# A change to a kernel

A Trainium2 kernel in raw Bass. Each change is traced through the code before it is run; then its result is given, and at the end why.

## The inputs

From the reference program:

~~~python
D_MODEL = 1024
BATCH = 1
SEQ = 512
DEPTH = 2
CHUNK = 64
N_MIXERS = 2
HEAD_SIZE = 64
N_HEADS = D_MODEL // HEAD_SIZE
D_FF = 4 * D_MODEL
CONV_WIDTH = 3
D_DECAY_LORA = 64
D_AAA_LORA = 64
D_MV_LORA = 32
D_GATE_LORA = 160
N_CONV_LAYERS = (DEPTH + 1) // 2
N_RWKV_LAYERS = DEPTH // 2
N_VRES = max(N_RWKV_LAYERS - 1, 0)
N_MOD = 6
NORM_EPS = 1e-6
GN_EPS = 64e-5
N_A_LAYERS = DEPTH // 2
N_B_LAYERS = DEPTH - N_A_LAYERS
GDN_HEADS = 8
GDN_DK = 128
GDN_DV = 128
GDN_KDIM = GDN_HEADS * GDN_DK
GDN_VDIM = GDN_HEADS * GDN_DV
QKV_DIM = 2 * GDN_KDIM + GDN_VDIM
GDN_PROJ_DIM = QKV_DIM + GDN_VDIM + 2 * GDN_HEADS
CONV_WIDTH_2 = 4
SB_HEADS = 8
SB_DH = D_MODEL // SB_HEADS
SB_DIM = SB_HEADS * SB_DH
Q_BLOCK = 128
D_FF_2 = -(-8 * D_MODEL // (3 * 256)) * 256
EPS = 1e-6
_drawn_inputs = setup_inputs
def setup_inputs(seed=0):
    out = dict(first_inputs(seed))
    for name, value in second_inputs(seed + 1).items():
        if name != "x":
            out[name + "_2"] = value
    return out
def setup_inputs(seed=0):
    import zlib
    import numpy as np
    out = dict(_drawn_inputs(seed))
    spreads = {}
    factors = {'rw_w1': 8.0,
     'rw_w2': 8.0,
     'rw_a0': 7.363,
     'rw_a1': 7.137,
     'rw_a2': 7.176,
     'rw_k_k': 2.97,
     'rw_ln_w': 7.011,
     'rw_ln_b': 8.0,
     'attn_norm_2': 5.245,
     'ffn_norm_2': 5.213,
     'gdn_o_gain_2': 8.0,
     'kv_norm_2': 24.507,
     'k_gain_2': 24.186,
     'sb_q_gain_2': 23.656}
    for name, (base, spread) in spreads.items():
        noise = np.random.default_rng([zlib.crc32(name.encode()), seed]).standard_normal(out[name].shape)
        drawn = base * np.exp(spread * noise) if base else spread * noise
        out[name] = __import__('jax').numpy.asarray(drawn.astype(out[name].dtype))
    for name, factor in factors.items():
        out[name] = (out[name] * factor).astype(out[name].dtype)
    return out
~~~

## The kernel

This version passes the check below. Parts that the changes do not touch are left out, as marked.

~~~python
from contextlib import ExitStack
import numpy as np
import concourse.bass as bass
from concourse import mybir
from concourse.alu_op_type import AluOpType as ALU
F32 = mybir.dt.float32
F32R = mybir.dt.float32r
ACT = mybir.ActivationFunctionType
P = 128
T = 512
KT = 8
D = 1024
COLS = {}
def _cols():
    at = 0
    for name, n in [("c", 8), ("norm_g", 32), ("final_g", 8), ("ada_b", 96), ("conv_w", 24), ("mu", 48),
                    ("w0", 8), ("a0", 8), ("k_k", 8), ("k_a", 8), ("r_k", 8), ("ln_w", 8), ("ln_b", 8),
                    ("attn_norm", 16), ("ffn_norm", 16), ("kv_norm", 8), ("gconv", 96),
                    ("o_gain", 1), ("k_gain", 1), ("q_gain", 1), ("a_log", 1), ("dt_bias", 1)]:
        COLS[name] = (at, n)
        at += n
    return at
NCOL = _cols()
TAB = {}
NMAIN = 7 * P + 66
# ... lines 26 to 29 left out
    def put(name, a):
        TAB[name] = (sum(x.shape[1] for x in parts), a.shape[1])
        parts.append(np.ascontiguousarray(np.broadcast_to(a, (P, a.shape[1])), dtype=np.float32))
# ... lines 33 to 46 left out
NTAB = tables().shape[1]
STREAM = {
# ... lines 49 to 55 left out
    def add(name, a, b):
        out.extend((name, i) for i in range(a, b))
    def mlp(layer):
        for g in range(2):
            add("m1", 16 * layer + 8 * g, 16 * layer + 8 * g + 8)
            add("m2", 16 * layer + 8 * g, 16 * layer + 8 * g + 8)
    def ffn(layer):
        for g in range(2):
            add("gu", 22 * layer + 11 * g, 22 * layer + 11 * g + 11)
            add("dn", 16 * layer + 8 * g, 16 * layer + 8 * g + 8)
# ... lines 66 to 85 left out
    def __init__(self, eng, fn, waits):
        self.eng, self.fn, self.waits = eng, fn, waits
        self.used, self.val, self.quiet = False, 0, False
class Dma:
    def __init__(self, sem, val):
        self.sem, self.val = sem, val
class Queues:
    def __init__(self, nc, ctx):
        self.nc = nc
        self.q = {e: [] for e in ("pe", "act", "dve", "pool", "sp")}
        self.sem = {e: ctx.enter_context(nc.semaphore("s_" + e)) for e in ("pe", "act", "dve", "pool")}
        self.ctx = ctx
        self.stores = []
    def add(self, eng, fn, waits):
        flat = []
        def walk(w):
            if w is None:
                return
            if isinstance(w, (list, tuple)):
                for x in w:
                    walk(x)
            else:
                flat.append(w)
                if isinstance(w, Op):
                    w.used = True
# ... lines 111 to 114 left out
    def pe(self, fn, *w):
        return self.add("pe", fn, w)
    def act(self, fn, *w):
        return self.add("act", fn, w)
    def dve(self, fn, *w):
        return self.add("dve", fn, w)
    def pool(self, fn, *w):
        return self.add("pool", fn, w)
    def dma(self, eng, dst, src, sem, count, *w):
        self.add(eng, lambda e: e.dma_start(dst, src).then_inc(sem, 16), w)
        return Dma(sem, 16 * (count + 1))
    def last(self, *engs):
        out = []
        for e in engs:
            ops = [op for op in self.q[e][-2:] if not op.quiet]
            out.extend(ops[-1:])
        return out
    def table(self, name):
        self.add("act", lambda e: e.preload_act_table_set(name), ()).quiet = True
# ... lines 134 to 148 left out
    def number(self):
        for ops in self.q.values():
            n = 0
            for op in ops:
                if op.used:
                    n += 1
                    op.val = n
class Banks:
    def __init__(self, tiles):
        self.tiles, self.free, self.n, self.held = tiles, [None] * len(tiles), 0, set()
    def get(self, hold=False):
        while self.n % len(self.tiles) in self.held:
            self.n += 1
        i = self.n % len(self.tiles)
        self.n += 1
        if hold:
            self.held.add(i)
        return i, self.tiles[i], self.free[i]
    def done(self, i, *ops):
        self.free[i] = list(ops)
        self.held.discard(i)
def build(nc, x, cols, tab, w, lo2, out, stop=None, dbg=None):
    ctx = ExitStack()
    with ctx:
        Q = Queues(nc, ctx)
        at = [16512]
        def place(name, shape, dt, off=None):
            size = 4 * int(np.prod(shape[1:]))
            if off is None:
                off = at[0]
                at[0] += (size + 31) // 32 * 32
            return nc.alloc_sbuf_tensor_at(name, shape, dt, offset=off)
        X = place("X", [P, KT, T], F32)
        hh_at = at[0]
        HH = place("HH", [P, KT, T], F32R)
        HL = place("HL", [P, KT, T], F32R)
        w_at = at[0]
        st_at = at[0]
        ST = place("ST", [P, 3, 2048], F32)
        WH = place("WH", [P, 3, 2048], F32R)
        WL = place("WL", [P, 3, 2048], F32R)
        ar_at = at[0]
        at[0] += 67648
        GH = place("GH", [P, 16, T], F32R, ar_at)
        GL = place("GL", [P, 16, T], F32R, ar_at + 32768)
        CC = place("CC", [P, NCOL], F32)
        TB = place("TB", [P, NMAIN], F32)
        MOD = place("MOD", [P, 96], F32)
        ADA = place("ADA", [P, 2, 512], F32)
        EX = place("EX", [P, 512], F32)
        RST = place("RST", [P, T], F32)
        ACC = place("ACC", [P, T], F32)
        TMP = place("TMP", [P, 2, T], F32)
        SM = place("SM", [P, 64], F32)
        assert at[0] <= 229368, at[0]
        def col(name, i=0):
            a, n = COLS[name]
            assert i < n
            return CC[:, a + i:a + i + 1]
        EPS = {1e-6: 0, 64e-5: 1}
        def eps_col(v):
            a, _ = TAB["eps"]
            return TB[:, a + EPS[v]:a + EPS[v] + 1]
        def tb(name, rows=slice(0, P)):
            a, n = TAB[name]
            return TB[rows, a:a + n]
        PS = [ctx.enter_context(nc.psum_tensor(f"ps{i}", [P, 512], F32)) for i in range(8)]
# ... lines 216 to 218 left out
        def semaphore(name):
            sem[name] = ctx.enter_context(nc.semaphore(name))
            return sem[name]
        s_x, s_cols, s_tab = semaphore("s_x"), semaphore("s_cols"), semaphore("s_tab")
        s_st = [semaphore(f"s_st{i}") for i in range(3)]
        s_ad = [semaphore(f"s_ad{i}") for i in range(8)]
        s_lo = semaphore("s_lo")
        s_out = semaphore("s_out")
        sched = order()
        class Weights:
            def __init__(self):
                self.loads, self.entries = 0, 0
                self.landed, self.read, self.split, self.used = {}, {}, {}, {}
                self.chunk, self.where = [], []
                for pos, (name, _) in enumerate(sched):
                    self.where.append(len(self.chunk))
                    if name != "ada":
                        self.chunk.append(pos)
                self.limit, self.fence = len(sched), []
                self.turns = [0, 0, 0]
            def shape(self, j):
                name, i = sched[self.chunk[j]]
                return STREAM[name]
            def load(self):
                pos = self.loads
                self.loads += 1
                s = pos % 3
                name, i = sched[pos]
                n, kt, c = STREAM[name]
                src = w[name][i]
                self.landed[pos] = Q.dma("sp", ST[:, s, 0:kt * c], src, s_st[s], self.turns[s],
                                         self.read.get(pos - 3), self.fence)
                self.turns[s] += 1
# ... lines 252 to 273 left out
            def cut(self, j):
                while j not in self.split and self.entries < min(len(sched), self.limit):
                    self.entry()
            def take(self, j):
                A.reduce()
                self.cut(j + 2)
                s = j % 3
                _, kt, c = self.shape(j)
                def view(W):
                    return W[:, s, 0:kt * c].rearrange("p (k c) -> p k c", k=kt)
                return view(WH), view(WL), self.split[j]
        W = Weights()
        turn = [0]
        h_free = [None]
        def next_chunk():
            turn[0] += 1
            return turn[0] - 1
# ... lines 291 to 295 left out
            def __init__(self):
                self.pending, self.cols = [], {}
                self.acc, self.used = [None, None], [None, None]
# ... lines 299 to 327 left out
            def reduce(self):
                for b, acc, ready, d in self.pending:
                    self.used[d] = self.columns(b, acc, ready)
                self.pending = []
            def need(self, layer, which):
                last = 48 * layer + 8 * which + 7
                while last not in self.cols:
                    self.reduce()
                    if last not in self.cols:
                        W.entry()
                return self.cols[last]
# ... lines 339 to 358 left out
        A = Ada()
        def modcol(layer, which, k):
            a = 48 * layer + 8 * which + k
            return MOD[:, a:a + 1]
        tmp_free = [None, None]
        tmp_n = [0]
        def tmp():
            i = tmp_n[0] % 2
            tmp_n[0] += 1
            return i, TMP[:, i, :], tmp_free[i]
        rms_state = {"acc": None, "acc_free": None, "rst_free": None}
        def square_add(k, ready):
            i, t, free = tmp()
            if k == 0:
                o = Q.act(lambda e: e.activation(ACC[:, :], X[:, k, :], ACT.Square), ready,
                          rms_state["acc_free"])
                rms_state["acc"] = o
                return
            o = Q.act(lambda e: e.activation(t, X[:, k, :], ACT.Square), ready, free)
            o = Q.pool(lambda e: e.tensor_tensor(ACC[:, :], ACC[:, :], t, ALU.add), o, rms_state["acc"])
            tmp_free[i] = o
            rms_state["acc"] = o
        def rsqrt(dst, t, ps, o, scale, eps, *free):
            Q.table("natural_log_exp_and_others")
            n = dst.shape[0]
            a = Q.act(lambda e, ps=ps: e.activation(dst, ps, ACT.Ln, scale=scale, bias=eps_col(eps)[0:n]), o, free)
            a = Q.act(lambda e: e.activation(dst, dst, ACT.Exp, scale=-0.5), a)
            b = Q.act(lambda e: e.activation(t, dst, ACT.Square), a)
            r = Q.dve(lambda e, ps=ps: e.scalar_tensor_tensor(out=t, in0=ps, scalar=eps / scale, in1=t, op0=ALU.add,
                                                       op1=ALU.mult), b)
            b = Q.dve(lambda e: e.tensor_scalar(t, t, -0.5 * scale, 1.5, ALU.mult, ALU.add), r)
            return r, Q.dve(lambda e: e.tensor_tensor(dst, dst, t, ALU.mult), b)
        def rsqrt_parts(dst, t, ps, o, scale, eps, *free):
            Q.table("natural_log_exp_and_others")
            n = dst.shape[0]
            a = Q.act(lambda e, ps=ps: e.activation(dst, ps, ACT.Ln, scale=scale, bias=eps_col(eps)[0:n]), o, free)
            a = Q.act(lambda e: e.activation(dst, dst, ACT.Exp, scale=-0.5), a)
            b = Q.act(lambda e: e.activation(t, dst, ACT.Square), a)
            def rest():
                r = Q.dve(lambda e, ps=ps: e.scalar_tensor_tensor(out=t, in0=ps, scalar=eps / scale, in1=t,
                                                           op0=ALU.add, op1=ALU.mult), b)
                c = Q.dve(lambda e: e.tensor_scalar(t, t, -0.5 * scale, 1.5, ALU.mult, ALU.add), r)
                return r, Q.dve(lambda e: e.tensor_tensor(dst, dst, t, ALU.mult), c)
            return rest
        def rms():
            i, ps, free = sml.get()
            m = Q.pe(lambda e, ps=ps: e.matmul(ps[:, :], tb("ones"), ACC[:, :], start=True, stop=True),
                     rms_state["acc"], free, d_tab)
            rms_state["acc_free"] = m
            n, t, tf = tmp()
            r, o = rsqrt(RST[:, :], t, ps[:, :], m, 1.0 / D, 1e-6, rms_state["rst_free"], tf)
            sml.done(i, r)
            tmp_free[n] = o
            return o
        def split_into(H, L, src, ready, free, bias=0.0):
            h = Q.act(lambda e: e.activation(H, src, ACT.Identity, bias=bias), ready, free)
            if isinstance(bias, float):
                lo = Q.dve(lambda e: e.tensor_tensor(L, src, H.bitcast(F32), ALU.subtract), h)
            else:
                lo = Q.dve(lambda e: e.scalar_tensor_tensor(out=L, in0=src, scalar=bias, in1=H.bitcast(F32),
                                                            op0=ALU.add, op1=ALU.subtract), h)
            return [h, lo]
        gain = {}
        def mod_gain(name, gname, g0, layer, which):
            o = A.need(layer, which)
            s = 8 + 8 * (len(gain) % 4)
            a = 48 * layer + 8 * which
            g = COLS[gname][0] + g0
            o = Q.dve(lambda e: e.scalar_tensor_tensor(out=SM[:, s:s + 8], in0=MOD[:, a:a + 8], scalar=1.0,
                                                       in1=CC[:, g:g + 8], op0=ALU.add, op1=ALU.mult),
                      o, d_cols)
            gain[name] = s
            return lambda k: SM[:, s + k:s + k + 1], o
# ... lines 432 to 462 left out
            def consume(m, ps, o):
                if gcol is None:
                    r = Q.dve(lambda e, ps=ps: e.tensor_tensor(X[:, m, :], X[:, m, :], ps[:, :], ALU.add), o)
                else:
                    r = Q.dve(lambda e, ps=ps: e.scalar_tensor_tensor(out=X[:, m, :], in0=ps[:, :], scalar=gcol(m),
                                                               in1=X[:, m, :], op0=ALU.mult, op1=ALU.add),
                              o, gready)
                x_ready[m] = r
                if squares:
                    square_add(m, r)
                return [r]
            return consume
        x_ready = [d_x] * KT
        def finish():
            o = x_ready
            Q.dma("sp", out, X[:, :, :], s_out, 0, o)
# ... lines 479 to 486 left out
                def hidden(m, ps, o):
                    i, t, free = tmp()
                    r = Q.act(lambda e, ps=ps: e.activation(t, ps[:, :], ACT.Relu), o, free)
                    s = Q.act(lambda e: e.activation(t, t, ACT.Square), r)
                    h = split_into(GH[:, m, :], GL[:, m, :], t, s, g_free[m])
                    tmp_free[i] = h
                    gready[m] = h
                    return [r]
# ... lines 495 to 498 left out
        def conv_mixer():
# ... lines 500 to 509 left out
            U = place("U", [P, 2, T + 2], F32, ar_at + 32768 + 16384)
            CV = place("CV", [P, 2, T], F32, ar_at + 32768 + 16384 + 8192)
# ... lines 512 to 615 left out
        def interleave(*gens):
            gens = list(gens)
            while gens:
                gens = [g for g in gens if next(g, gens) is not gens]
        def rwkv_mixer():
            NE = float(np.exp(-0.5))
            A.need(1, 5)
            GBT = EX
            rstd = rms()
            gc, gr = mod_gain("rwkv", "norm_g", 16, 1, 1)
            HT = place("HT", [P, KT, T + 1], F32, ar_at)
            base = ar_at + 16448
            RR = place("RR", [P, KT, T], F32, base)
            KK = place("KK", [P, KT, T], F32, base + 16384)
            VV = place("VV", [P, KT, T], F32, base + 32768)
            XX = place("XX", [P, 512], F32, base + 49152)
# ... lines 632 to 658 left out
            def lora(j, jobs, ready):
                wh, wl, cut = W.take(j)
                for c0, r0, fn, dst in jobs:
                    i, ps, free = big.get()
                    for k in range(KT):
                        for part, (a, b) in enumerate(((wh, HH), (wh, HL), (wl, HH))):
                            o = Q.pe(lambda e, a=a, b=b, k=k, c0=c0, part=part, ps=ps: e.matmul(
                                ps[:, :], a[:, k, c0:c0 + P], b[:, k, :], start=(k == 0 and part == 0),
                                stop=(k == KT - 1 and part == 2)), free, cut, ready[k])
                    r1 = P if r0 != 0 or dst is not WA else 64
                    r = Q.act(lambda e, r0=r0, r1=r1, ps=ps, fn=fn, dst=dst: e.activation(
                        dst[r0:r1, :], ps[r0:r1, :], fn), o)
                    big.done(i, r)
                W.used[j] = o
                h_free[0] = o
                return r
            WA, GA, GB = ADA[:, 0, :], ADA[:, 1, :], GBT[:, :]
# ... lines 676 to 679 left out
            W.limit = sched.index(("wo", 0))
            for dst, n in ((RR, 0), (KK, 2), (VV, 3)):
                def keep(m, ps, o, dst=dst):
                    return [Q.act(lambda e, ps=ps: e.activation(dst[:, m, :], ps[:, :], ACT.Copy), o)]
                h_free[0] = dense(4, HH, HL, mix(n), keep)
            fence = Q.last("pe", "act", "dve", "pool")
            at_ = [w_at]
            def scratch(name, shape):
                a = at_[0]
                at_[0] += 4 * int(np.prod(shape[1:]))
                return place(name, shape, F32, a)
            LO2 = scratch("LO2", [P, 3, D])
            TB2 = scratch("TB2", [P, 8, P])
            BK = scratch("BK", [P, 8, P])
            AR = scratch("AR", [P, 2, 8, P])
            GT = scratch("GT", [P, 2, 2, 8, P])
            BT = scratch("BT", [P, 2, 2, 8, 64])
            VS = scratch("VS", [P, 2, 2, 8, 64])
            LT = scratch("LT", [P, 8, P])
            TN = scratch("TN", [P, 8, P])
            UN = scratch("UN", [P, 8, P])
            assert at_[0] <= ar_at
            TT = place("TT", [P, 2, 8, P], F32, ar_at)
            TE = place("TE", [P, 4, T], F32, ar_at + 8192)
            SS = XX[:, 0:128]
            SE = XX[:, 128:256]
            X1 = XX[:, 256:320]
            EC = XX[:, 320:336].rearrange("p (b c) -> p b c", b=2)
# ... lines 708 to 711 left out
            def tb2(name):
                return TB2[:, (TAB[name][0] - NMAIN) // P, :]
            zx = Q.pool(lambda e: e.memset(XX[:, :], 0.0), fence)
            T1, T2, T3, T5, T6, T0 = TE[:, 0, :], TE[:, 1, :], TE[:, 2, :], TE[:, 3, :], RST[:, :], ACC[:, :]
            F1, F2 = TMP[:, 0, :], TMP[:, 1, :]
            prep_b, inv_b = Banks(PS[0:4]), Banks(PS[4:6])
            PY, PC = PS[6], PS[7]
            state = {}
            first = [fence]
            tprev = {"bk": None, "lt": None, "elem": fence}
            hready = [None] * KT
            def h64(ap):
                return ap.rearrange("p (c t) -> p c t", t=64)
            def prep(m):
                b = m % 2
                st = state[m] = {}
                old = state.get(m - 2, {}).get("done")
                ms = slice(m * P, m * P + P)
                el = tprev["elem"]
                i, ps, free = prep_b.get()
                o = Q.pe(lambda e, ps=ps: e.matmul(ps[:, :], LO2[0:64, 0, ms], WA[0:64, :], start=True, stop=True),
                         d_lo, free, fence, wa)
                sg = Q.act(lambda e, ps=ps: e.activation(T0, ps[:, :], ACT.Sigmoid, bias=col("w0", m)), o, el)
                prep_b.done(i, sg)
                i, ps, free = prep_b.get()
                o = Q.pe(lambda e, ps=ps: e.matmul(ps[:, :], LO2[64:128, 0, ms], WA[64:128, :], start=True,
                                            stop=True), d_lo, free)
                ao = Q.act(lambda e, ps=ps: e.activation(T5, ps[:, :], ACT.Sigmoid, bias=col("a0", m)), o, el)
                prep_b.done(i, ao)
                kko = Q.dve(lambda e: e.tensor_scalar(T6, KK[:, m, :], col("k_k", m), None, ALU.mult), el)
                yield
                for c in range(8):
                    cs = slice(64 * c, 64 * c + 64)
                    so = Q.dve(lambda e, cs=cs: e.tensor_tensor_scan(T1[:, cs], tb("ones")[:, 0:64], T0[:, cs],
                                                                     0.0, ALU.mult, ALU.add), sg, el)
                yield
                cp = Q.dve(lambda e: e.tensor_tensor(T0, T1, T0, ALU.subtract), so)
                ep = Q.act(lambda e: e.activation(T2, T1, ACT.Exp, scale=-NE), so)
                em = Q.act(lambda e: e.activation(T3, T1, ACT.Exp, scale=NE), so)
                e0 = Q.act(lambda e: e.activation(T0, T0, ACT.Exp, scale=-NE), cp)
                sq = Q.act(lambda e: e.activation(T1, T6, ACT.Square), kko, cp, em)
                yield
                i, ps, free = prep_b.get()
                o = Q.pe(lambda e, ps=ps: e.matmul(ps[:, :], tb("bones"), T1, start=True, stop=True), sq, free)
                nr = Q.act(lambda e, ps=ps: e.activation(T1, ps[:, :], ACT.Sqrt), o)
                prep_b.done(i, nr)
                yield
                o = Q.dve(lambda e: e.tensor_scalar(T1, T1, 1e-12, None, ALU.max), nr)
                o = Q.dve(lambda e: e.reciprocal(T1, T1), o)
                yield
                kn = Q.dve(lambda e: e.tensor_tensor(T6, T6, T1, ALU.mult), o)
                o = Q.dve(lambda e: e.tensor_scalar(T1, T5, 1.0, col("k_a", m), ALU.subtract, ALU.mult), ao,
                          kn)
                k2 = Q.dve(lambda e: e.scalar_tensor_tensor(out=KK[:, m, :], in0=T1, scalar=1.0,
                                                            in1=KK[:, m, :], op0=ALU.add, op1=ALU.mult), o)
                yield
                aa = Q.dve(lambda e: e.scalar_tensor_tensor(out=AR[:, b, :, 0:64], in0=h64(T6), scalar=-1.0,
                                                            in1=h64(T0), op0=ALU.mult, op1=ALU.mult),
                           kn, e0, old)
                rr = Q.dve(lambda e: e.tensor_tensor(AR[:, b, :, 64:128], h64(RR[:, m, :]), h64(T2),
                                                     ALU.mult), ep, old)
                ec = Q.act(lambda e: e.activation(EC[:, b, :], h64(T2)[:, :, 63], ACT.Copy), ep, old, zx)
                yield
                o = Q.dve(lambda e: e.tensor_tensor(T5, T5, T6, ALU.mult), aa)
                for hh in range(2):
                    rows = slice(64 * hh, 64 * hh + 64)
                    ba, ka = (0, 64) if hh == 0 else (64, 0)
                    b1 = Q.dve(lambda e, rows=rows, ba=ba: e.tensor_tensor(
                        BK[rows, :, ba:ba + 64], h64(T5[rows]), h64(T3[rows]), ALU.mult), o, em, tprev["bk"])
                    b2 = Q.dve(lambda e, rows=rows, ka=ka: e.tensor_tensor(
                        BK[rows, :, ka:ka + 64], h64(KK[rows, m, :]), h64(T3[rows]), ALU.mult), k2)
                rk = Q.dve(lambda e: e.scalar_tensor_tensor(out=T1, in0=RR[:, m, :], scalar=col("r_k", m),
                                                            in1=KK[:, m, :], op0=ALU.mult, op1=ALU.mult), k2)
                tprev["elem"] = [rk, b2, ec]
                yield
                i, ps, free = prep_b.get()
                bo = Q.pe(lambda e, ps=ps: e.matmul(ps[:, :], tb("bones"), T1, start=True, stop=True), rk, free)
                tprev["elem"] = [rk, b2, ec, bo]
                bonus = Q.dve(lambda e, ps=ps: e.tensor_tensor(RR[:, m, :], ps[:, :], VV[:, m, :], ALU.mult), bo, rr)
                prep_b.done(i, bonus)
                gts = {}
                for half in range(2):
                    for hh in range(2):
                        rows = slice(64 * hh, 64 * hh + 64)
                        i, ps, free = prep_b.get()
                        for q in range(4):
                            c = 4 * half + q
                            o = Q.pe(lambda e, c=c, q=q, rows=rows, ps=ps: e.matmul(
                                ps[:, P * q:P * q + P], BK[rows, c, :], AR[rows, b, c, :], start=True,
                                stop=True), b1, b2, aa, rr, free)
                        mk = tb("rwm")[:, None, :].broadcast_to((P, 4, P))
                        g = Q.dve(lambda e, half=half, hh=hh, ps=ps, mk=mk: e.tensor_tensor(
                            GT[:, b, hh, 4 * half:4 * half + 4, :],
                            ps[:, :].rearrange("p (n c) -> p n c", c=P), mk, ALU.mult), o, old)
                        prep_b.done(i, g)
                        gts[hh] = g
                        yield
                vz = Q.pool(lambda e: e.memset(VS[:, b, :, :, :], 0.0), old, fence)
                l0 = Q.pool(lambda e: e.tensor_tensor(
                    LT[:, :, :].rearrange("p c (h t) -> p h c t", h=2), GT[:, b, :, :, 0:64],
                    tb("bones").rearrange("p (h t) -> p h t", h=2)[:, :, None, :].broadcast_to((P, 2, 8, 64)),
                    ALU.mult), gts[0], gts[1], tprev["lt"])
                mk = tb2("upp0")[:, None, :].broadcast_to((P, 8, P))
                idb = tb("ident")[:, None, :].broadcast_to((P, 8, P))
                t0 = Q.pool(lambda e: e.tensor_tensor(TT[:, b, :, :], LT[:, :, :], mk, ALU.mult), l0, old,
                            d_tb, fence)
                t0 = Q.pool(lambda e: e.tensor_tensor(TT[:, b, :, :], TT[:, b, :, :], idb, ALU.add), t0)
                bt = []
                for hh in range(2):
                    rows = slice(64 * hh, 64 * hh + 64)
                    i, ps, free = prep_b.get()
                    for c in range(8):
                        o = Q.pe(lambda e, c=c, rows=rows, ps=ps: e.transpose(
                            ps[:, 64 * c:64 * c + 64], BK[rows, c, :], tb("idk", rows)), free)
                    t_ = Q.act(lambda e, hh=hh, ps=ps: e.activation(BT[:, b, hh, :, :], h64(ps[:, :]),
                                                                    ACT.Copy), o, old)
                    prep_b.done(i, t_)
                    bt.append(t_)
                    yield
                tprev["bk"] = o
                i, ps, free = prep_b.get()
                for c in range(8):
                    for hh in range(2):
                        o = Q.pe(lambda e, c=c, hh=hh, ps=ps: e.matmul(
                            ps[64 - 64 * hh:128 - 64 * hh, 64 * c:64 * c + 64],
                            VV[:, m, 64 * c:64 * c + 64], tb("ident")[:, 64 * hh:64 * hh + 64],
                            start=True, stop=True), free)
                for hh in range(2):
                    rows = slice(64 - 64 * hh, 128 - 64 * hh)
                    v = Q.act(lambda e, hh=hh, rows=rows, ps=ps: e.activation(
                        VS[rows, b, hh, :, :], h64(ps[rows, :]), ACT.Copy), o, vz)
                    bt.append(v)
                prep_b.done(i, v)
                vdone = [o, bonus]
                yield
                i, ps, free = prep_b.get()
                Q.pe(lambda e, ps=ps: e.matmul(ps[:, :], LO2[:, 1, ms], GA, start=True, stop=False), free, ga)
                o = Q.pe(lambda e, ps=ps: e.matmul(ps[:, :], LO2[96:128, 2, ms], GB[96:128, :], start=False,
                                            stop=True))
                go = Q.act(lambda e, ps=ps: e.activation(VV[:, m, :], ps[:, :], ACT.Copy), o, vdone)
                prep_b.done(i, go)
                tto = None
                yield
# ... lines 855 to 859 left out
                tprev["lt"] = Q.last("pe")
                st.update(pre=[aa, rr, gts[0], gts[1]] + bt, tt=tto, ec=ec, bonus=bonus, go=go)
            sfree = {"s": zx, "x1": None, "pc": None, "py": None, "f": Q.last("act", "dve")}
            def chain(m):
                b = m % 2
                st = state[m]
                s = Q.pool(lambda e: e.memset(SS, 0.0), sfree["s"])
                x1, pc = sfree["x1"], sfree["pc"]
                so = [s]
                ry = None
                for c in range(8):
                    se = Q.pool(lambda e, c=c: e.tensor_scalar(SE, SS, EC[:, b, c:c + 1], None, ALU.mult),
                                so, st["ec"])
                    for hh in range(2):
                        r = slice(64 * hh, 64 * hh + 64)
                        Q.pe(lambda e, r=r, c=c: e.matmul(PC[r, 0:64], AR[:, b, c, 0:64], SS[:, r],
                                                          start=True, stop=False), so, st["pre"], pc)
                        o = Q.pe(lambda e, r=r, c=c, hh=hh: e.matmul(
                            PC[r, 0:64], GT[:, b, hh, c, 0:64], VS[:, b, hh, c, :], start=False, stop=True))
                    ry = Q.pe(lambda e, c=c: e.matmul(PY[:, 64 * c:64 * c + 64], SS, AR[:, b, c, 64:128],
                                                      start=True, stop=False), sfree["py"])
                    xo = Q.dve(lambda e: e.tensor_copy(X1, PC[:, 0:64]), o, x1)
                    yield
                    o = Q.pe(lambda e, c=c: e.matmul(PC[:, 64:128], TT[:, b, c, :], X1, start=True,
                                                     stop=True), xo, st["tt"], pc)
                    x1 = o
                    v0 = Q.act(lambda e, c=c: e.activation(VS[0:64, b, 0, c, :], PC[0:64, 64:128], ACT.Copy),
                               o)
                    v1 = Q.dve(lambda e, c=c: e.tensor_copy(VS[64:128, b, 1, c, :], PC[64:128, 64:128]), o)
                    yield
                    for hh, vo in ((0, v0), (1, v1)):
                        r = slice(64 * hh, 64 * hh + 64)
                        o = Q.pe(lambda e, r=r, c=c, hh=hh: e.matmul(
                            PC[r, 128:192], BT[:, b, hh, c, :], VS[:, b, hh, c, :], start=True, stop=True),
                            vo)
                    for hh, vo in ((0, v0), (1, v1)):
                        r = slice(64 * hh, 64 * hh + 64)
                        yo = Q.pe(lambda e, r=r, c=c, hh=hh: e.matmul(
                            PY[r, 64 * c:64 * c + 64], VS[:, b, hh, c, :], GT[:, b, hh, c, 64:128],
                            start=False, stop=True))
                    so = []
                    for hh in range(2):
                        r = slice(64 * hh, 64 * hh + 64)
                        so.append(Q.dve(lambda e, r=r, c=c: e.scalar_tensor_tensor(
                            out=SS[r, r], in0=PC[r, 128:192], scalar=EC[r, b, c:c + 1], in1=SE[r, r],
                            op0=ALU.mult, op1=ALU.add), o, se, ry))
                    pc = so
                    yield
                sfree.update(s=[so, yo], x1=x1, pc=pc)
                st["done"] = [yo, so]
                y = KK[:, m, :]
                yc = Q.act(lambda e: e.activation(y, PY[:, :], ACT.Copy), yo)
                sfree["py"] = yc
                i, ps, free = sml_f.get()
                o = Q.pe(lambda e, ps=ps: e.matmul(ps[:, :], tb("bones"), y, start=True, stop=True), yc, free)
                o = Q.dve(lambda e, ps=ps: e.scalar_tensor_tensor(out=y, in0=ps[:, :], scalar=-1.0 / 64, in1=y,
                                                           op0=ALU.mult, op1=ALU.add), o)
                sml_f.done(i, o)
                q = Q.act(lambda e: e.activation(F1, y, ACT.Square), o, sfree["f"])
                yield
                i, ps, free = sml_f.get()
                o = Q.pe(lambda e, ps=ps: e.matmul(ps[:, :], tb("bones"), F1, start=True, stop=True), q, free)
                r, o = rsqrt(F1, F2, ps[:, :], o, 1.0 / 64, 64e-5)
                sml_f.done(i, r)
                o = Q.dve(lambda e: e.scalar_tensor_tensor(out=y, in0=y, scalar=col("ln_w", m), in1=F1,
                                                           op0=ALU.mult, op1=ALU.mult), o)
                o = Q.dve(lambda e: e.scalar_tensor_tensor(out=y, in0=y, scalar=col("ln_b", m),
                                                           in1=RR[:, m, :], op0=ALU.add, op1=ALU.add), o,
                          st["bonus"])
                o = Q.dve(lambda e: e.tensor_tensor(y, y, VV[:, m, :], ALU.mult), o, st["go"])
                hready[m] = split_into(HH[:, m, :], HL[:, m, :], y, o, h_free[0])
                sfree["f"] = o
                yield
            sml_f = prep_b
            PREP_STEPS, CHAIN_STEPS = 40, 27
            for _ in prep(0):
                pass
            for m in range(8):
                nxt = prep(m + 1) if m < 7 else iter(())
                due = 0
                for _ in chain(m):
                    due += PREP_STEPS
                    while due >= CHAIN_STEPS:
                        due -= CHAIN_STEPS
                        next(nxt, None)
                for _ in nxt:
                    pass
            W.fence = Q.last("pe", "act", "dve", "pool")
            for bk in (big, sml):
                for i in range(4):
                    bk.done(i, *W.fence)
            tmp_free[0] = tmp_free[1] = W.fence
            rms_state["acc_free"] = rms_state["rst_free"] = W.fence
# ... lines 953 to 956 left out
            for m in range(16):
                g_free[m] = Q.last("pe", "dve", "act", "pool")
        def swiglu(layer):
            base = 8 * layer
            ready = norm_split(lambda k: col("ffn_norm", base + k), d_cols, None, rms())
            final = layer == 1
            for g in range(2):
# ... lines 964 to 978 left out
                h_free[0] = dense(11, HH, HL, ready, hidden)
                last = dense(8, GH, GL, gready, residual(None, None, g == 1 and not final))
                for m in range(16):
                    g_free[m] = last
        def gdn_mixer():
# ... lines 984 to 993 left out
            ready = norm_split(lambda k: col("attn_norm", k), d_cols, None, rms())
            fence = Q.last("pe", "act", "dve", "pool")
            OF = place("OF", [P, 8, T], F32, ar_at)
            area = [ar_at + 16384]
            def scratch(name, shape):
                size = (4 * int(np.prod(shape[1:])) + 31) // 32 * 32
                area[0] += size
                assert area[0] <= ar_at + 67648, name
                return place(name, shape, F32, area[0] - size)
            TB2 = scratch("TG2", [P, 7, P])
            UU = scratch("UU", [P, 3, T + 3])
            ZZ = [scratch("ZZ0", [P, T])[:, :], ADA[:, 0, :], ADA[:, 1, :]]
            GC = scratch("GC", [P, 72])
            GG = EX
# ... lines 1008 to 1015 left out
            def tb2(name):
                return TB2[:, (TAB[name][0] - NMAIN) // P - 1, :]
# ... lines 1018 to 1055 left out
            DK = P ** -0.5
# ... lines 1057 to 1083 left out
            def v4(p_):
                return p_[:, :].rearrange("p (c t) -> p c t", c=4)
            def bc(a):
                return a[:, None, :].broadcast_to((P, 4, P))
            def head(h):
                b = h % 2
                S = sets[b]
                QQ, KG, VG, KB = (S[n][:, :] for n in ("q", "k", "v", "kb"))
                DD, LT, TTh, TN, AI = (v4(S[n]) for n in ("d", "l", "t", "n", "a"))
                SG = S["s"]
# ... lines 1094 to 1163 left out
                EG, EK = S["l"][:, :], S["t"][:, :]
# ... lines 1165 to 1173 left out
                t0 = Q.dve(lambda e: e.tensor_tensor(TTh, TTh, bc(tb("ident")), ALU.add), t0)
# ... lines 1175 to 1189 left out
                XK, XV, KD, WT, US = TN, UN, DD, v4(S["kb"]), v4(S["v"])
# ... lines 1191 to 1263 left out
            HALF = 18
# ... lines 1265 to 1286 left out
        def sb_mixer():
            rstd = rms()
            KS = place("KS", [P, 8, T], F32, ar_at)
            VT = place("VT", [P, 4, D], F32, ar_at + 16384)
            QS = place("QS", [P, 8, T], F32, ar_at + 32768)
            fence = Q.last("pe", "act", "dve", "pool")
            SCALE = P ** -0.5
            def heads(dst, gname, ready_to):
                held = []
                def flush():
                    while held:
                        held.pop(0)()
                def consume(m, ps, o):
                    flush()
                    i = m % 2
                    t = SQ[:, i, :]
                    a = Q.act(lambda e, ps=ps: e.activation(t, ps[:, :], ACT.Square), o, h_free_t[i], fence)
                    g = Q.dve(lambda e, ps=ps: e.tensor_scalar(dst[:, m, :], ps[:, :], col(gname), None, ALU.mult),
                              o, fence, a)
                    held.append(lambda: norm(m, i, t, a, g))
                    return [a, g]
                def norm(m, i, t, a, g):
                    j, p2, pf = sml.get()
                    q = Q.pe(lambda e: e.matmul(p2[:, :], tb("ones"), t, start=True, stop=True), a, pf)
                    i2, t2, f2 = tmp()
                    r, b = rsqrt(t, t2, p2[:, :], q, 1.0 / P, 1e-6, f2)
                    sml.done(j, r)
                    tmp_free[i2] = b
                    b = Q.dve(lambda e: e.tensor_tensor(dst[:, m, :], dst[:, m, :], t, ALU.mult), b, g)
                    h_free_t[i] = b
                    ready_to[m] = b
                return consume, flush
            SQ = place("SQ", [P, 2, T], F32, ar_at + 49152)
# ... lines 1320 to 1350 left out
            LFT = [place(f"LF{b}", [P, 1280], F32, (st_at, ar_at + 49152)[b % 2] + 5120 * (b // 2))
                   for b in range(4)]
            ZST = [place(f"ZS{b}", [P, T], F32, (st_at, ar_at + 49152)[b % 2] + 10240 + 2048 * (b // 2))
                   for b in range(4)]
            ATT = [place(f"AT{b}", [P, T], F32, (st_at, ar_at + 49152)[b % 2] + 14336 + 2048 * (b // 2))
# ... lines 1356 to 1364 left out
            def attend(h):
                b = h % 4
                LF, ZS, AT = LFT[b], ZST[b], ATT[b]
                jo, po, pfo = ob.get()
                lf = {}
                def scores(j):
                    w_ = T - P * j
                    L, Z = LF[:, off[j]:off[j] + w_], ZS[:, 0:w_]
# ... lines 1373 to 1460 left out
        def _(e):
            Q.emit("sp", e)
            e.wait_ge(s_out, 16)
        @block.scalar
        def _(e):
            Q.emit("act", e)
        @block.vector
        def _(e):
            Q.emit("dve", e)
        @block.gpsimd
        def _(e):
            Q.emit("pool", e)
        @block.tensor
        def _(e):
            Q.emit("pe", e)
def layout(inputs):
    def vec(a):
        return np.asarray(a).reshape(-1, P).T
    def chunks(a, c=256):
        a = np.asarray(a)
        k, n = a.shape
        return np.ascontiguousarray(a.reshape(k // P, P, n // c, c).transpose(2, 1, 0, 3)).reshape(n // c, P, -1)
    def rowpad(a):
        z = np.zeros((P, 1), np.float32)
        z[:a.shape[0], 0] = a
        return z
# ... lines 1487 to 1498 left out
    def cat(*a):
        return np.concatenate(a, axis=0)
# ... lines 1501 to 1514 left out
    def gu(a):
        f = a.shape[1] // 2
        return chunks(np.concatenate([a[:, s + i * P:s + i * P + P] for i in range(22) for s in (0, f)], axis=1))
    def m2(a, n):
        return cat(*[chunks(a[i * n * P:(i + 1) * n * P], P) for i in range(2)])
# ... lines 1520 to 1535 left out
def kernel(**inputs):
    import concourse.bacc as bacc
    from concourse.bass_utils import run_bass_kernel_spmd
    nc = bacc.Bacc("TRN2", target_bir_lowering=False, num_devices=1)
    arrays = {k: np.ascontiguousarray(v) for k, v in layout(inputs).items()}
    t = {k: nc.dram_tensor(k, v.shape, F32, kind="ExternalInput").ap() for k, v in arrays.items()}
    out = nc.dram_tensor("out", (P, KT, T), F32, kind="ExternalOutput").ap()
    build(nc, t["x"], t["cols"], t["tab"], {k: t["w_" + k] for k in STREAM}, t["lo2"], out)
    r = run_bass_kernel_spmd(nc, [arrays], core_ids=[0])
    y = r.results[0]["out"]
    return np.ascontiguousarray(y.transpose(1, 0, 2).reshape(D, T).T).reshape(1, T, D)
~~~

## The check

Each version is built for the chip and then run in the instruction-level simulator with its race detector on. The run must end, and the outputs must be finite and agree with the reference within bounds. A version can fail by a data race, a semaphore race, a deadlock, NaN or inf, wrong values, a read of memory that it has not written, or a refusal by the build. The simulator fills memory that was never written with NaN and refuses most reads of bytes that still belong to an earlier tile. The race detector takes semaphore waits and drains, with what follows from them, as order. Queue order serves between TensorE's matmuls and transposes, except in the row-tile case below; on another engine it does not order a compute instruction's write after an earlier compute instruction's read, whatever the distance. It also counts as data races, when nothing orders them, two engines on one PSUM bank and 32-partition quadrant, reads included; two matmuls from different row tiles of one tiling mode into one bank and quadrant; and two Pool instructions in which different Q7 cores both read or both write the same 16 partitions, the cores being counted from each operand's start partition. A wait on an engine's compute instruction covers its earlier compute instructions. Most reads of SBUF or PSUM bytes last written under another tensor's name are refused, padding included.

## Change 1, to the kernel above

~~~diff
--- before.py
+++ after.py
@@ -725,7 +725,6 @@
             def prep(m):
                 b = m % 2
                 st = state[m] = {}
-                old = state.get(m - 2, {}).get("done")
                 ms = slice(m * P, m * P + P)
                 el = tprev["elem"]
                 i, ps, free = prep_b.get()
@@ -753,18 +752,25 @@
                 yield
                 i, ps, free = prep_b.get()
                 o = Q.pe(lambda e, ps=ps: e.matmul(ps[:, :], tb("bones"), T1, start=True, stop=True), sq, free)
-                nr = Q.act(lambda e, ps=ps: e.activation(T1, ps[:, :], ACT.Sqrt), o)
+                nr = Q.dve(lambda e, ps=ps: e.tensor_scalar(F1, ps[:, :], 1e-24, None, ALU.max), o, sfree["f"])
                 prep_b.done(i, nr)
-                yield
-                o = Q.dve(lambda e: e.tensor_scalar(T1, T1, 1e-12, None, ALU.max), nr)
-                o = Q.dve(lambda e: e.reciprocal(T1, T1), o)
+                a_ = Q.act(lambda e: e.activation(T1, F1, ACT.Ln), nr, o)
+                a_ = Q.act(lambda e: e.activation(T1, T1, ACT.Exp, scale=-0.5), a_)
+                a_ = Q.act(lambda e: e.activation(F2, T1, ACT.Square), a_)
+                yield
+                o = Q.dve(lambda e: e.scalar_tensor_tensor(out=F2, in0=F1, scalar=-0.5, in1=F2, op0=ALU.mult,
+                                                           op1=ALU.mult), a_)
+                o = Q.dve(lambda e: e.scalar_tensor_tensor(out=T1, in0=F2, scalar=1.5, in1=T1, op0=ALU.add,
+                                                           op1=ALU.mult), o)
+                sfree["f"] = o
                 yield
                 kn = Q.dve(lambda e: e.tensor_tensor(T6, T6, T1, ALU.mult), o)
                 o = Q.dve(lambda e: e.tensor_scalar(T1, T5, 1.0, col("k_a", m), ALU.subtract, ALU.mult), ao,
                           kn)
                 k2 = Q.dve(lambda e: e.scalar_tensor_tensor(out=KK[:, m, :], in0=T1, scalar=1.0,
                                                             in1=KK[:, m, :], op0=ALU.add, op1=ALU.mult), o)
-                yield
+                yield "elements"
+                old = state.get(m - 2, {}).get("done")
                 aa = Q.dve(lambda e: e.scalar_tensor_tensor(out=AR[:, b, :, 0:64], in0=h64(T6), scalar=-1.0,
                                                             in1=h64(T0), op0=ALU.mult, op1=ALU.mult),
                            kn, e0, old)
@@ -807,7 +813,7 @@
                         gts[hh] = g
                         yield
                 vz = Q.pool(lambda e: e.memset(VS[:, b, :, :, :], 0.0), old, fence)
-                l0 = Q.pool(lambda e: e.tensor_tensor(
+                l0 = Q.dve(lambda e: e.tensor_tensor(
                     LT[:, :, :].rearrange("p c (h t) -> p h c t", h=2), GT[:, b, :, :, 0:64],
                     tb("bones").rearrange("p (h t) -> p h t", h=2)[:, :, None, :].broadcast_to((P, 2, 8, 64)),
                     ALU.mult), gts[0], gts[1], tprev["lt"])
@@ -868,8 +874,6 @@
                 so = [s]
                 ry = None
                 for c in range(8):
-                    se = Q.pool(lambda e, c=c: e.tensor_scalar(SE, SS, EC[:, b, c:c + 1], None, ALU.mult),
-                                so, st["ec"])
                     for hh in range(2):
                         r = slice(64 * hh, 64 * hh + 64)
                         Q.pe(lambda e, r=r, c=c: e.matmul(PC[r, 0:64], AR[:, b, c, 0:64], SS[:, r],
@@ -889,8 +893,10 @@
                     yield
                     for hh, vo in ((0, v0), (1, v1)):
                         r = slice(64 * hh, 64 * hh + 64)
+                        Q.pe(lambda e, r=r: e.matmul(PC[r, 128:192], tb("ident")[:, r], SS[:, r], start=True,
+                                                     stop=False), vo)
                         o = Q.pe(lambda e, r=r, c=c, hh=hh: e.matmul(
-                            PC[r, 128:192], BT[:, b, hh, c, :], VS[:, b, hh, c, :], start=True, stop=True),
+                            PC[r, 128:192], BT[:, b, hh, c, :], VS[:, b, hh, c, :], start=False, stop=True),
                             vo)
                     for hh, vo in ((0, v0), (1, v1)):
                         r = slice(64 * hh, 64 * hh + 64)
@@ -900,9 +906,8 @@
                     so = []
                     for hh in range(2):
                         r = slice(64 * hh, 64 * hh + 64)
-                        so.append(Q.dve(lambda e, r=r, c=c: e.scalar_tensor_tensor(
-                            out=SS[r, r], in0=PC[r, 128:192], scalar=EC[r, b, c:c + 1], in1=SE[r, r],
-                            op0=ALU.mult, op1=ALU.add), o, se, ry))
+                        so.append(Q.dve(lambda e, r=r, c=c: e.tensor_scalar(
+                            SS[r, r], PC[r, 128:192], EC[r, b, c:c + 1], None, ALU.mult), o, st["ec"], ry))
                     pc = so
                     yield
                 sfree.update(s=[so, yo], x1=x1, pc=pc)
@@ -910,17 +915,23 @@
                 y = KK[:, m, :]
                 yc = Q.act(lambda e: e.activation(y, PY[:, :], ACT.Copy), yo)
                 sfree["py"] = yc
-                i, ps, free = sml_f.get()
+                st["y"] = yc
+            def tail(m):
+                st, y = state[m], KK[:, m, :]
+                i, ps, free = prep_b.get()
+                yc = st["y"]
                 o = Q.pe(lambda e, ps=ps: e.matmul(ps[:, :], tb("bones"), y, start=True, stop=True), yc, free)
                 o = Q.dve(lambda e, ps=ps: e.scalar_tensor_tensor(out=y, in0=ps[:, :], scalar=-1.0 / 64, in1=y,
                                                            op0=ALU.mult, op1=ALU.add), o)
-                sml_f.done(i, o)
+                prep_b.done(i, o)
                 q = Q.act(lambda e: e.activation(F1, y, ACT.Square), o, sfree["f"])
                 yield
-                i, ps, free = sml_f.get()
+                i, ps, free = prep_b.get(hold=True)
                 o = Q.pe(lambda e, ps=ps: e.matmul(ps[:, :], tb("bones"), F1, start=True, stop=True), q, free)
-                r, o = rsqrt(F1, F2, ps[:, :], o, 1.0 / 64, 64e-5)
-                sml_f.done(i, r)
+                rest = rsqrt_parts(F1, F2, ps[:, :], o, 1.0 / 64, 64e-5)
+                yield
+                r, o = rest()
+                prep_b.done(i, r)
                 o = Q.dve(lambda e: e.scalar_tensor_tensor(out=y, in0=y, scalar=col("ln_w", m), in1=F1,
                                                            op0=ALU.mult, op1=ALU.mult), o)
                 o = Q.dve(lambda e: e.scalar_tensor_tensor(out=y, in0=y, scalar=col("ln_b", m),
@@ -930,20 +941,48 @@
                 hready[m] = split_into(HH[:, m, :], HL[:, m, :], y, o, h_free[0])
                 sfree["f"] = o
                 yield
-            sml_f = prep_b
-            PREP_STEPS, CHAIN_STEPS = 40, 27
-            for _ in prep(0):
+            preps = {0: prep(0)}
+            def filler(m):
+                post = tail(m - 1) if m else iter(())
+                cur = preps.get(m + 1, iter(()))
+                more = m + 2 < 8
+                if more:
+                    preps[m + 2] = prep(m + 2)
+                for n, _ in enumerate(cur):
+                    yield
+                    if n % 2 == 1:
+                        if next(post, done) is not done:
+                            yield
+                        elif more and n > NEXT_FROM:
+                            more = next(preps[m + 2]) != "elements"
+                            yield
+                for _ in post:
+                    yield
+                while more:
+                    more = next(preps[m + 2]) != "elements"
+                    yield
+            done = object()
+            NEXT_FROM, FILL_STEPS, CHAIN_STEPS = 18, 42, 24
+            for _ in preps[0]:
+                pass
+            preps[1] = prep(1)
+            while next(preps[1]) != "elements":
                 pass
             for m in range(8):
-                nxt = prep(m + 1) if m < 7 else iter(())
+                fill = filler(m)
                 due = 0
+                used = 0
                 for _ in chain(m):
-                    due += PREP_STEPS
+                    due += FILL_STEPS if m < 7 else 8
                     while due >= CHAIN_STEPS:
                         due -= CHAIN_STEPS
-                        next(nxt, None)
-                for _ in nxt:
-                    pass
+                        used += next(fill, done) is not done
+                cnt = 0
+                for _ in fill:
+                    cnt += 1
+                print("left", m, cnt, used)
+            for _ in tail(7):
+                pass
             W.fence = Q.last("pe", "act", "dve", "pool")
             for bk in (big, sml):
                 for i in range(4):
~~~

### Trace

1. The diff, in order.
   - `prep`: `old` is read later, after `yield "elements"`.
   - Key norm: `Sqrt`/`max`/`reciprocal` on T1 becomes DVE `max` into F1, then Ln, Exp, Square and a Newton step over F1, F2 and T1. `sfree["f"]` is set there.
   - `l0` moves from Pool to DVE (LT, GT).
   - `chain`: the Pool `se` is removed. An identity matmul of SS starts PC[r,128:192] and BT accumulates on it. `so` becomes `tensor_scalar`.
   - The end of `chain` becomes `tail(m)`, with `prep_b`, one held bank and `rsqrt_parts`.
   - Driver: `filler` interleaves prep m+1, tail m-1 and the elements part of prep m+2, and prints counts.

2. Moved `old`: can it be stale or missing? Prep 0 and prep 1 find no state -2 or -1, so None. The elements of prep 2 run in `filler(0)`. Its resume comes in `filler(1)`, after chain 0 ended with `st["done"] = [yo, so]`, so `state[0]["done"]` exists. Prep 7 is advanced in `filler(5)` and resumed in `filler(6)`, after chain 5. Everything before the marker touches T0 to T6, F1, F2, KK[:, m] and prep_b, none of it indexed by b. The writes to AR[b], EC[b], GT[b], VS[b] and TT[b] all come after the new line.

3. Shared T buffers: can the elements of prep m+2 overwrite what prep m+1 still reads? `el = tprev["elem"]` is evaluated at the generator's first `next`, at n > 18 of `cur` or after `cur` ends. Past the marker, prep m+1 sets `[rk, b2, ec, bo]` after two yields, so the list is complete by then. T0, T3, T5 and T6 have their last readers on DVE before `rk`; T2 is read by `rr` and `ec`, T1 by `bo`. A wait on an engine's compute instruction covers its earlier compute instructions. `sg`, `ao`, `kko` and the scan all wait on `el`; the later ACT writers follow them.

4. New norm, arithmetic. With s the sum of squares, x = max(s, 1e-24) and T1 = exp(-0.5 ln x). F2 becomes (-0.5x)·T1², and T1 becomes (F2 + 1.5)·T1, one Newton step for x^-0.5. The old value was 1/max(√s, 1e-12), the same function. At the floor, T1 is 1e12 and T1² is 1e24, finite in fp32. The Trainium skill's ScalarE page says a pass of the compiler back end puts a table load before an activation that needs one, so the missing `Q.table` here is not a wrong-table read.

5. New norm, order. `nr` waits for the matmul and `sfree["f"]`. Ln writes T1 after `nr` and after `o`, the matmul that read T1. Square writes F2 on ACT behind Ln, which waits for `nr`; that DVE wait covers the earlier DVE readers of F2. `a_` gates the first STT, and the second waits on it. F1 is written before it is read, under the name TMP, and so is F2.

6. `sfree["f"]` is updated only after a yield that lies between F2's Square and its DVE reader. Can a tail slip into that gap and write F1? In `filler` the elements step sits in the `elif`, reached only when `next(post, done)` has returned `done`; the trailing `while more` follows `for _ in post`. So tail m-1 is finished before the elements of m+2 begin, and these are drained before `filler(m)` ends. Tail m begins in `filler(m+1)` and sees the STT as `sfree["f"]`. First trips: prep 0 sets it, prep 1 waits for that, prep 2 follows in `filler(0)`, tail 0 in `filler(1)`. Tail 6 has no elements beside it and tail 7 runs alone. The gap is never entered by a tail.

7. Tail. `prep_b` has banks 0 to 3. The held index is skipped in `get` and dropped by `done(i, r)` after `rest()`. All other prep gets that are printed close before their yield. In the tail, Ln waits for the matmul that read F1; `r` waits for Square, hence for Ln's PSUM read too. The DVE rewrite of y waits behind `r`, which covers ACT's `q` read of y. `y` itself comes from `yc`, stored as `st["y"]`. `bonus` and `go` are still waited for.

8. `l0` on DVE. It waits for gts and `tprev["lt"]`, the same waits as before. The earlier reader of LT on Pool is `t0`. Is the rewrite ordered after it? Lines 855 to 859 and the inverse are left out. Pool queue order gave no write-after-read credit before either, so the PE wait carried that edge, and it is still in the call. `t0` waits for `l0` explicitly, so the Pool work behind it inherits the LT wait. The next write of GT[b] waits for `old`, which lies behind `st["tt"]`. Operands are SBUF fp32, all from partition 0, so the start quadrants agree.

9. Chain values. lhsT `ident[:, r]` (128×64) and rhs SS[:, r] (128×64) give SS[r, r] on PC's partitions r. BT then adds, and `so` multiplies by EC: (S + BᵀV)·EC, equal to the old PC·EC + SE. start=True clears bits over the whole PC bank in quadrants 0,1 or 2,3. The groups at columns 0:64 and 64:128 are closed by then, and PY is another bank. The order per hh is ident, then BT, with nothing between them in the same quadrants.

10. Chain order, removed waits. `se` waited for `so` and `st["ec"]`; the former is still awaited by the PE head matmul, the latter is now on the DVE `so`. The identity matmul reads SS on PE after that head matmul's wait on `so`. It writes PC quadrants 0,1 after `v0` and 2,3 after `v1`, the last readers of these quadrants before it, so no PE write meets an ACT or DVE read. `so` waits for `o`, the BT matmul of hh=1, which is after both identity reads. TensorE matmuls start and complete in program order according to the Trainium skill, and all these operands use K=128, one row tile. For c=0, `pc` and `so=[s]` cover the previous head pair; for c=7, `sfree["s"]=[so, yo]` covers the next memset.

11. EC reuse: its DVE readers `so` are in `old`, which the next `ec` awaits. SE has no reader left.

12. Deadlock: each wait names an op already appended, so emission order satisfies every queue. `preps.get(8)` is empty and `more` is false at m=6 and 7, so no exhausted `next` raises.

13. Weighing: no fault was found. The riskiest new access is F1/F2 shared between prep elements and the tail; the line that closes it is `if next(post, done) is not done:`, with the full drain by `for _ in fill:`. A residue of doubt stays with the unseen inverse lines. The forecast is a pass.

Verdict before the run: it passes the check (chance of passing: 88 in 100).

### Result

The version passed the check.

## Why change 1 passed

A near version failed with a data race:

~~~text
PsumBankConflict: PSUM bank conflict (core 0): PE WRITE(ps7) and the earlier Activation READ(ps7) both use PSUM bank 7, partitions 0-31, and nothing orders them: the earlier instruction is Activation instruction #342 and engine PE is only synchronized with Activation instructions through #340.
Prior Instruction I-1619 : ACT Activation wait:S[s_pe]>=183 out=[dt.float32@VS_81_set:[[2048, 64], [1, 64]]] in=[dt.float32@ps7_set+64:[[512, 64], [1, 64]], 0, 1, 0] func=ActivationFunctionType.Copy  update:S[s_act]++1
[cut]
~~~

From that version to this one:

~~~diff
--- before.py
+++ after.py
@@ -895,5 +895,5 @@
                         r = slice(64 * hh, 64 * hh + 64)
                         Q.pe(lambda e, r=r: e.matmul(PC[r, 128:192], tb("ident")[:, r], SS[:, r], start=True,
-                                                     stop=False))
+                                                     stop=False), vo)
                         o = Q.pe(lambda e, r=r, c=c, hh=hh: e.matmul(
                             PC[r, 128:192], BT[:, b, hh, c, :], VS[:, b, hh, c, :], start=False, stop=True),
@@ -972,13 +972,14 @@
                 fill = filler(m)
                 due = 0
+                used = 0
                 for _ in chain(m):
                     due += FILL_STEPS if m < 7 else 8
                     while due >= CHAIN_STEPS:
                         due -= CHAIN_STEPS
-                        next(fill, None)
+                        used += next(fill, done) is not done
                 cnt = 0
                 for _ in fill:
                     cnt += 1
-                print("left", m, cnt)
+                print("left", m, cnt, used)
             for _ in tail(7):
                 pass
~~~

The easiest place to break was the new first matmul into `PC[r, 128:192]`. It replaces `start=True` on the BT matmul, which carried `vo`, so the bank's first write after the copies `v0` and `v1` is now the identity matmul. PC is `PS[7]`. `v0` is the ACT read of `PC[0:64, 64:128]`, `v1` the DVE read of `PC[64:128, 64:128]`; the columns differ from 128:192, but bank and quadrants are the same.

The near version issued the identity matmul without `vo`. Its message shows exactly that pair: a PE write of ps7, partitions 0-31, against Activation #342, an `ActivationFunctionType.Copy` from `ps7_set+64` into VS, with PE synchronized only through #340. The wait on the following BT matmul came too late.

In the passing version `stop=False), vo)` makes hh=0 wait for `v0` and hh=1 for `v1`, so each quadrant pair is written after its reader. In the kernel before the change, the BT matmul was the first PE write there and its own `vo` protected it.

The deciding rule, two engines on one bank and quadrant with nothing ordering them, is in the message and in the Trainium skill's PSUM page, which measured the collision on trn2. The other near-version edits only count steps.

The trace in hindsight. The forecast was right. Step 10 decided it: it says the identity matmul "writes PC quadrants 0,1 after `v0` and 2,3 after `v1`", which is the order the near version lacked. Step 13 named another place, F1/F2, as the riskiest access, while the near run broke on PSUM bank 7. Step 8 rested partly on the left-out inverse lines for the readers of LT, and step 7 spoke only of the printed prep gets; the pass settles both doubts for the simulator.

To carry over. When a matmul is put in front of an accumulation group in a PSUM bank that another engine has just read, check that the new first write carries the wait the old first write had, even if the columns are disjoint.
